# A change to a kernel

A Trainium2 kernel in raw Bass. Each change is traced through the code before it is run; then its result is given, and at the end why.

## The inputs

From the reference program:

~~~python
D_MODEL = 1024
BATCH = 1
SEQ = 256
DEPTH = 1
CHUNK = 64
CONV_K = 4
GDN_HEADS = D_MODEL // 128
GDN_DK = 128
GDN_DV = 128
GDN_QK = GDN_HEADS * GDN_DK
GDN_V = GDN_HEADS * GDN_DV
GDN_CONV_CH = 2 * GDN_QK + GDN_V
SSD_P = 64
SSD_HEADS = D_MODEL // SSD_P
SSD_G = 2
SSD_N = 128
SSD_INNER = SSD_HEADS * SSD_P
SSD_BC = SSD_G * SSD_N
SSD_CONV_CH = SSD_INNER + 2 * SSD_BC
MIX_WIDTH = GDN_V + SSD_INNER
IN_WIDTH = GDN_CONV_CH + GDN_V + 2 * GDN_HEADS + SSD_INNER + SSD_CONV_CH + SSD_HEADS
N_EXPERTS = 32
TOP_K = 4
D_FF = D_MODEL
SWIGLU_ALPHA = 1.702
SWIGLU_LIMIT = 7.0
EXPERT_BLOCK = 128
EPS = 1e-6
_first_inputs = first_inputs
_narrow_inputs = first_inputs
NSA_HEADS = 8
NSA_KV_GROUPS = 2
NSA_HEADS_PER_GROUP = NSA_HEADS // NSA_KV_GROUPS
NSA_HEAD_DIM = 64
CMP_BLOCK = 32
CMP_STRIDE = 16
CMP_RATIO = CMP_BLOCK // CMP_STRIDE
CMP_HIDDEN = 256
SLC_BLOCK = 64
SLC_TOPK = 16
WINDOW = 512
Q_BLOCK = 128
GLA_HEADS = 4
GLA_KEY_DIM = 64
GLA_VAL_DIM = 128
GLA_RANK = 16
def setup_inputs(seed=0):
    out = dict(first_inputs(seed))
    for name, value in second_inputs(seed + 1).items():
        if name != "x":
            out[name + "_2"] = value
    return out
def setup_inputs(seed=0):
    import zlib
    import numpy as np
    out = dict(_drawn_inputs(seed))
    spreads = {}
    factors = {'ssd_d': 8.0,
     'g_mix_2': 8.0,
     'cmp_pos_k_2': 38.218,
     'cmp_w1_k_2': 4.803,
     'cmp_b1_k_2': 64.0,
     'cmp_w2_k_2': 4.559,
     'cmp_b2_k_2': 64.0,
     'cmp_pos_v_2': 33.275,
     'cmp_b1_v_2': 33.64,
     'cmp_b2_v_2': 33.611,
     'gla_b_a_2': 8.0,
     'gla_norm_g_2': 8.0,
     'g_ffn_2': 5.455,
     'b_grp_2': 64.0,
     'b_exp_2': 24.296,
     'g_final_2': 8.287}
    for name, (base, spread) in spreads.items():
        noise = np.random.default_rng([zlib.crc32(name.encode()), seed]).standard_normal(out[name].shape)
        drawn = base * np.exp(spread * noise) if base else spread * noise
        out[name] = jnp.asarray(drawn.astype(out[name].dtype))
    for name, factor in factors.items():
        out[name] = (out[name] * factor).astype(out[name].dtype)
    return out
~~~

## The kernel

This version passes the check below. Parts that the changes do not touch are left out, as marked.

~~~python
import concourse.bass as bass
from concourse import mybir
from contextlib import ExitStack
import math
F32 = mybir.dt.float32
I32 = mybir.dt.int32
ALU = mybir.AluOpType
ACT = mybir.ActivationFunctionType
X_AXIS = mybir.AxisListType.X
P = 128
D = 1024
T = 2
KD = D // P
# ... lines 14 to 17 left out
NE = 32
CAP = 64
CAP2 = 32
QUAD = 4
ESLOTS = 8
class Chain:
    def __init__(self, eng, sem):
        self.eng, self.sem, self.n = eng, sem, 0
    def __call__(self, ins):
        ins.then_inc(self.sem, 1)
# ... lines 28 to 32 left out
def program(nc, a, out):
    V, A, G, M = nc.vector, nc.scalar, nc.gpsimd, nc.tensor
# ... lines 35 to 38 left out
    def sem(name):
        if cleared:
            given.append(cleared.pop(0))
        else:
            made.append(ctx.enter_context(nc.semaphore(name)))
            given.append(made[-1])
        return given[-1]
    def recycle(sems):
        with nc.Block() as block:
            @block.sync
            def _(sp):
# ... lines 50 to 52 left out
            def _(pool):
# ... lines 54 to 56 left out
            def _(act):
# ... lines 58 to 61 left out
    ident = sb("ident", [P, P])
    tri_le = sb("tri_le", [P, P])
    tri_lt = sb("tri_lt", [P, P])
    ones = sb("ones", [P, P])
# ... lines 66 to 74 left out
    arena = sb("arena", [P, 25600])
    ps = ctx.enter_context(nc.psum_tensor("ps", [P, 8, 512], F32))
    def ar(at, *dims):
        n = math.prod(dims)
        assert at + n <= 25600, (at, dims)
        v = arena[:, at:at + n]
        if len(dims) == 1:
            return v
        names = "abcd"[:len(dims)]
        pat = f"p ({' '.join(names)}) -> p {' '.join(names)}"
        return v.rearrange(pat, **dict(zip(names, dims)))
# ... lines 86 to 89 left out
    x_res = ar(0, T, D)
    mix = ar(2048, T, 2 * D)
    c_v, c_a, c_g = Chain(V, sem("vector_order")), Chain(A, sem("scalar_order")), Chain(G, sem("gpsimd_order"))
    def vv(ins):
        return c_v(ins)
# ... lines 95 to 100 left out
    def rep(ap, n):
        return ap.unsqueeze(1).to_broadcast([ap.shape[0], n] + list(ap.shape[1:]))
# ... lines 103 to 106 left out
    tmp2 = folds[:, 76:76 + 2 * NE].rearrange("p (t e) -> p t e", t=T)
# ... lines 108 to 236 left out
    def conv_unit(dve, u, src, dst, tap0, bias0, ready, taken, taps):
# ... lines 238 to 243 left out
        for s in (1, 2, 3):
            ins = V.scalar_tensor_tensor(dst(u)[:, s:T * P], src[:, 0:T * P - s], w[3 - s], dst(u)[:, s:T * P],
# ... lines 246 to 248 left out
            else:
                ins.then_inc(taken, 1)
    with nc.Block() as block:
        @block.sync
        def _(sp):
# ... lines 254 to 257 left out
            sp.dma_start(x_res, a["x"][0].rearrange("(t p) d -> p t d", p=P)).then_inc(s_x, 16)
# ... lines 259 to 271 left out
        def _(pool):
# ... lines 273 to 277 left out
            G.memset(ones[:, :], 1.0).then_inc(s_const, 1)
# ... lines 279 to 310 left out
        def _(pe):
# ... lines 312 to 327 left out
            M.transpose(ps[:, 7, 0:32], rowsC[0:32, :], ident[0:32, 0:32]).then_inc(s_first, 1)
# ... lines 329 to 341 left out
            for u in range(8):
                if u == 2:
                    pe.wait_ge(s_hk, 4)
                if u == 4:
                    pe.wait_ge(s_rows, 48)
                    M.transpose(ps[:, 7, 64:160], rowsA[0:96, :], ident[0:96, 0:96])
                    M.transpose(ps[:, 7, 160:220], rowsB[0:60, :], ident[0:60, 0:60]).then_inc(s_first, 1)
# ... lines 349 to 387 left out
        def _(act):
# ... lines 389 to 400 left out
            for t in range(T):
                A.activation(hn[:, t, :], x_res[:, t, :], ACT.Square, accum_out=ss[:, t:t + 1]).then_inc(s_ss, 1)
# ... lines 403 to 429 left out
        def _(dve):
# ... lines 431 to 433 left out
            for t in range(T):
                V.tensor_scalar(hn[:, t, :], x_res[:, t, :], rstd[:, t:t + 1], None, ALU.mult).then_inc(s_h, 1)
# ... lines 436 to 504 left out
    with nc.Block() as block:
        @block.sync
        def _(sp):
# ... lines 508 to 510 left out
        def _(pool):
            G.memset(ones128, float(P)).then_inc(s_on, 1)
# ... lines 513 to 518 left out
        def _(pe):
# ... lines 520 to 596 left out
        def _(act):
# ... lines 598 to 611 left out
            def squares(t):
                act.wait_ge(s_yg, t + 1)
                for g in range(2):
                    A.activation(ysq[:, 512 * g:512 * g + 512], yb[:, 512 * g:512 * g + 512], ACT.Square,
                                 accum_out=gss[:, g:g + 1]).then_inc(s_var3, 1)
# ... lines 617 to 653 left out
        def _(dve):
# ... lines 655 to 657 left out
            def pair_exponents(t, q):
# ... lines 659 to 662 left out
                for h in range(8):
                    ins = V.scalar_tensor_tensor(dmat[:, 8 * q + h, :], ps[:, 6 + h // 4, (h % 4) * P:(h % 4 + 1) * P],
                                                 acum[:, 8 * q + h:8 * q + h + 1], neg_u, ALU.subtract, ALU.add)
                ins.then_inc(s_dx, 1)
# ... lines 667 to 670 left out
            def operands(t):
# ... lines 672 to 676 left out
                for g in range(2):
                    ins = V.tensor_tensor(abc[:, 8 * g:8 * g + 8, :], dmat[:, 8 * g:8 * g + 8, :],
                                          rep(cbT[:, g, :], 8), ALU.mult)
                ins.then_inc(s_m3, 1)
            def outputs(t):
                vv(V.tensor_tensor(sqh, xh, bcast(heads[:, 48:64], SP_), ALU.mult))
                dve.wait_ge(s_y3, t + 1)
                ins = V.tensor_tensor(yb, ysq, banks(6, 2, 1024), ALU.add)
                if t == 0:
                    ins.then_inc(s_y3t, 1)
# ... lines 687 to 789 left out
    s_h2 = sem("second_normed_ready")
    s_h2T = sem("second_normed_transposed")
    s_h2Tt = sem("second_normed_transposed_taken")
    s_lp, s_lpt = sem("router_partial_logits"), sem("router_partial_logits_taken")
    s_lg = sem("router_logits_ready")
    s_nm = sem("router_max_ready")
    s_el = sem("router_exponentials")
    s_rk = sem("ranks_ready")
    s_tab1 = sem("first_slots_and_gates_ready")
    s_bdn = sem("down_bias_loaded")
    s_iota = sem("columns_numbered")
    s_one1, s_xg1 = sem("experts1_onehot_ready"), sem("experts1_gathered")
    s_bs1, s_GTt1 = sem("experts1_bias_selector_ready"), sem("experts1_gated_transposed_taken")
    s_y21 = sem("experts1_result_taken")
    s_bgu = sem("gate_up_biases_loaded")
    MAXP = T * P // CAP
    NI = MAXP * NE + 2
    slot_of = ar(13600, T, NI)
    gate_of = ar(13600 + T * NI, T, NI)
    iota_row = sb("iota_row", [P, 2, CAP])
    MAXP2 = T * P // CAP2
    NI2 = NE + QUAD
    slot_of2, gate_of2 = ar(13600, T, NI2), ar(13600 + T * NI2, T, NI2)
    iota_all = masks[:, 0:T, :].rearrange("p a b -> p (a b)")
    passes = sb("passes", [1, 1], I32)
# ... lines 815 to 827 stand in the diff
    sel = small[:, 64:128].rearrange("p (t e) -> p t e", t=T)
    m8 = small[:, 160:176].rearrange("p (t e) -> p t e", t=T)
    nm = small[:, 176:178]
    s1 = small[:, 178:179]
    gs = small[:, 180:182]
# ... lines 833 to 843 stand in the diff
        vv(V.tensor_scalar(cmax[:, 1:2], cmax[:, 0:1], float(cap), 1.0, ALU.is_gt, ALU.add))
        for b in range(2, T * P // cap):
            vv(V.scalar_tensor_tensor(cmax[:, 1:2], cmax[:, 0:1], float(b * cap), cmax[:, 1:2], ALU.is_gt, ALU.add))
        vv(V.tensor_copy(passes[0:1, 0:1], cmax[0:1, 1:2]))
    def select_first(l, m8, sel, tmp):
        n = l.shape[1]
        vv(V.max(m8, l))
        vv(V.tensor_scalar(tmp, l, m8[:, 0:1], None, ALU.is_equal))
        cum = scratch_cum[:, 0:n]
        vv(V.tensor_tensor_scan(cum, ones[:, 0:n], tmp, 0.0, ALU.mult, ALU.add))
        vv(V.scalar_tensor_tensor(sel, cum, 1.0, tmp, ALU.is_le, ALU.mult))
    def later_tables(pool, s_tables):
        gg(G.memset(slot_of[:, :, NI - 2:NI], -1.0))
# ... lines 857 to 860 left out
        for b in range(1, MAXP):
            gg(G.tensor_scalar(slot_of[:, :, b * NE:(b + 1) * NE], tmp2, -1.0 - b * CAP, None, ALU.add))
    def first_ranks(rank_bank):
        M.matmul(ps[:, rank_bank, 0:32], tri_lt[:, :], sel[:, 0, :], start=True, stop=True, skip_group_check=True)
        M.matmul(ps[:, rank_bank, 32:64], ones[:, :], sel[:, 0, :], start=False, stop=False, skip_group_check=True)
        M.matmul(ps[:, rank_bank, 64:96], ones[:, :], sel[:, 0, :], start=False, stop=False, skip_group_check=True)
# ... lines 867 to 872 stand in the diff
                     start=True, stop=False, skip_group_check=True)
    def expert_slot(n, k, w):
        if n < SLOTS:
            return slot(n, k, w)
        return ar(14336 + SLOT * (n - SLOTS), k, w)
    def spare_slot(pieces, k, w):
        rows = []
# ... lines 880 to 883 left out
    class ExpertLoads:
        def __init__(self, name, chunks, count, per_done, unroll, most, spare=()):
            self.name, self.chunks, self.count, self.per_done, self.unroll, self.most = name, chunks, count, per_done, unroll, most
            self.turn = count * unroll
# ... lines 888 to 893 left out
        def load(self, sp, item, j):
            src, k, w = self.chunks(item + j // self.count)[j % self.count]
            n = (j - self.shift) % ESLOTS
            sp.dma_start(expert_slot(n, k, w), src).then_inc(self.full[n], 16)
        def load_first(self, sp, slots):
            for n, freed, count in slots:
                sp.wait_ge(freed, count)
                src, k, w = self.chunks(n // self.count)[n % self.count]
                if n < ESLOTS:
                    sp.dma_start(expert_slot(n, k, w), src).then_inc(self.full[n], 16)
                else:
                    row = 0
                    for at, size in self.spare[n - ESLOTS]:
                        sp.dma_start(ar(at, size // w, w), src[:, row:row + size // w, :]).then_inc(self.spare_full[n - ESLOTS], 16)
                        row += size // w
# ... lines 909 to 944 left out
    halves = [slice(CAP * j, CAP * (j + 1)) for j in range(2)]
    def by_stripe(v):
        return v.rearrange("p (k q) -> p q k", k=KD)
# ... lines 948 to 955 left out
    loads1 = ExpertLoads("experts1", gate_up_down, 6, 1, 4, MAXP, [((0, 2048), (4096, 2048))])
    bias_all, bias_dn = ar(24064, 512), ar(23040, 512)
    bsel1 = [masks[:, 2 + 2 * i:4 + 2 * i, :].rearrange("p a b -> p (a b)").rearrange("p (s c) -> p s c", s=4) for i in range(2)]
    onehot1, GT1, y21 = ar(12800, T, P), ar(13312, T, P), ar(11776, 512)
    lgp = ar(12288, T, P)
    def make_onehot(onehot, slots, pair, ready):
        for t in range(T):
            for j in range(2):
                ins = V.tensor_scalar(onehot[:, t, halves[j]], iota_row[:, 0, :], slots(t, pair * 2 + j), None, ALU.is_equal)
        ins.then_inc(ready, 1)
    def gather_half(x_tok, onehot, half, bank, ready):
        for k4 in range(4):
            k = 4 * half + k4
            for t in range(T):
                last = M.matmul(ps[:, bank, k4 * P:(k4 + 1) * P], x_tok[:, t, k * P:(k + 1) * P],
                                onehot[:, t, :], start=(t == 0), stop=(t == T - 1))
        last.then_inc(ready, 1)
    def first_slot_of(t, i):
        return slot_of[:, t, i:i + 1]
    def any_slot_of(t, i):
        return slot_of[:, t, bass.ds(i, 1)]
# ... lines 977 to 990 left out
    with nc.Block() as block:
        @block.sync
        def _(sp):
# ... lines 994 to 1000 left out
            sp.dma_start(rw, a["router_w"][0].rearrange("(p k) e -> p k e", p=P)).then_inc(s_n2, 16)
            ra.load(sp, len(ra.chunks))
            loads1.load_first(sp, [(2, s_ada, 12), (3, s_mixg, 2), (4, s_mixg, 2), (5, s_mixg, 2), (0, s_wout, 7), (1, s_wout, 8)])
            sp.wait_ge(s_h2, 2)
            for g in range(4):
                sp.dma_start(bias_all[32 * g:32 * g + 32, :], b_gu[:, 512 * g:512 * g + 512]).then_inc(s_bgu, 16)
            loads1.load_first(sp, [(6, s_h2, 2), (7, s_lp, 2), (8, s_lp, 2)])
        @block.gpsimd
        def _(pool):
            for s in over:
                pool.sem_clear(s)
            for t in range(T):
                pool.wait_ge(s_L, t + 1)
                pool.wait_ge(s_lc, t + 1)
                G.tensor_tensor(LM[t][:, :, 0:HB], Lm[t][:, :, HB:P], rep(masks[:, 0, 0:HB], GH), ALU.mult).then_inc(s_lm, 1)
            for i, (lv, t, g) in enumerate(STEPS):
# ... lines 1017 to 1022 left out
                G.tensor_tensor(diagonal(LM[t], g), Lm[t][:, 4 * g:4 * g + 4, HB:P],
                                rep(masks[:, lv, 0:HB], 4), ALU.mult).then_inc(s_lm, 1)
                if i in (3, 7):
                    pool.wait_ge(s_qk, i // 4 + 1)
                    G.tensor_tensor(qkd[i // 4], qkd[i // 4], rep(tri_le[:, :], GH), ALU.mult).then_inc(s_qm, 1)
                if i in (11, 15):
# ... lines 1029 to 1031 left out
                    G.tensor_tensor(zz, zz, rep(gng, GH), ALU.mult).then_inc(s_zg, 1)
            G.iota(iota_row[:, :, :], pattern=[[0, 2], [1, CAP]], base=0, channel_multiplier=0,
                   allow_small_or_imprecise_dtypes=True).then_inc(s_iota, 1)
            pool.wait_ge(s_nm, 2)
            later_tables(pool, s_tab1)
        @block.tensor
        def _(pe):
            def toks(t):
                return slice(t * P, (t + 1) * P)
            def decay_rows(t, b):
                for h in range(GH):
                    last = M.matmul(cell(b, h), gbc[t][:, h, :], tri_le[:, :], start=(h % 4 == 0), stop=False, skip_group_check=True)
                return last
            def decay_columns(t, b):
                for g in range(2):
                    last = M.matmul(ps[:, b + g, :], tri_le[:, :], bcast(dec[:, t, 4 * g:4 * g + 4], P), start=False, stop=True,
                                    skip_group_check=True)
# ... lines 1049 to 1133 left out
            def beside(piece):
# ... lines 1135 to 1150 left out
                elif kind == "spread":
# ... lines 1152 to 1156 left out
                    M.matmul(ps[:, 7, :], ones[:, :], mod_parts[j % 2]).then_inc(s_comb, 1)
# ... lines 1158 to 1194 left out
            def mixed_transposes(t):
# ... lines 1196 to 1198 left out
                for k in range(KD):
                    last = M.transpose(ps[:, 6 + k // 4, (k % 4) * P:(k % 4 + 1) * P], mix[:, t, k * P:(k + 1) * P], ident[:, :])
# ... lines 1201 to 1214 left out
            def normed_transposes(t):
                pe.wait_ge(s_h2, t + 1)
                for k in range(KD):
                    last = M.transpose(ps[:, (2, 6)[t] + k // 4, (k % 4) * P:(k % 4 + 1) * P],
                                       h2[:, t, k * P:(k + 1) * P], ident[:, :])
                last.then_inc(s_h2T, 1)
            def partial_logits(t):
# ... lines 1222 to 1226 left out
                last.then_inc(s_lp, 1)
            def router_logits(t):
                pe.wait_ge(s_lpt, t + 1)
                M.matmul(ps[:, 5 + 2 * t, 0:NE], lgp[:, t, :], pick[:, 0:NE]).then_inc(s_lg, 1)
            normed_transposes(0)
            start_from_residual(0)
# ... lines 1233 to 1247 stand in the diff
        @block.scalar
        def _(act):
            for t in range(T):
                A.activation(gbc[t], bcast(dec[:, t, 0:8], P), ACT.Copy, scale=-1.0).then_inc(s_gbc, 1)
# ... lines 1252 to 1314 left out
            for t in range(T):
# ... lines 1316 to 1318 left out
                act.wait_ge(s_lp, t + 1)
# ... lines 1320 to 1324 left out
        def _(dve):
# ... lines 1326 to 1331 left out
            def start_inverse(t):
                dve.wait_ge(s_lm, t + 1)
                V.tensor_tensor(Xi[t][:, :, 0:HB], rep(ident2, GH), LM[t][:, :, 0:HB], ALU.subtract).then_inc(s_xi, 1)
# ... lines 1335 to 1404 left out
            def squares(t):
                dve.wait_ge(s_osq, t + 1)
                V.tensor_reduce(oss[:, t, :], LM[t], X_AXIS, ALU.add).then_inc(s_oss, 1)
            def gated(t, b):
                dve.wait_ge(s_or, t + 1)
                vv(V.reciprocal(oss[:, t, :], oss[:, t, :]))
# ... lines 1411 to 1425 left out
            def norm(t):
                vv(V.tensor_tensor(h2w[t], x_res[:, t, :], mods[:, 2, :], ALU.mult))
                dve.wait_ge(s_rt2, t + 1)
                vv(V.reciprocal(ss2[:, t:t + 1], ss2[:, t:t + 1]))
                V.scalar_tensor_tensor(by_stripe(h2[:, t, :]), h2w[t].rearrange("p (q k) -> p q k", k=KD), ss2[:, t:t + 1],
                                       mods[:, 1, :].rearrange("p (q k) -> p q k", k=KD), ALU.mult, ALU.add).then_inc(s_h2, 1)
            def route(t):
                dve.wait_ge(s_lg, t + 1)
                vv(V.tensor_tensor(lg[:, t, :], ps[:, 5 + 2 * t, 0:NE], rb, ALU.add))
                select_top(dve, lg[:, t, :], 4, m8[:, t, :], sel[:, t, :], tmpe, s1)
                V.tensor_scalar(nm[:, t:t + 1], m8[:, t, 0:1], -1.0, None, ALU.mult).then_inc(s_nm, 1)
            add_projected(0)
            norm(0)
            add_projected(1)
# ... lines 1440 to 1448 stand in the diff
            vv(V.reciprocal(gs, gs))
            V.tensor_tensor(gate_of[:, :, 0:NE], gate_of[:, :, 0:NE], bcast(gs, NE), ALU.mult).then_inc(s_tab1, 1)
            pass_count(4, CAP)
# ... lines 1452 to 1456 left out
    def experts(loads, x_tok):
# ... lines 1458 to 1463 left out
        onehot, gated, GT, bsel = onehot1, ar(13056, T, P), GT1, bsel1
        name, s_done = loads.name, loads.s_done
        s_one, s_xg, s_bs, s_GTt, s_y2 = s_one1, s_xg1, s_bs1, s_GTt1, s_y21
# ... lines 1467 to 1477 left out
        with nc.Block() as block:
            @block.sync
            def _(sp):
# ... lines 1481 to 1492 left out
            def _(pool):
                G.memset(bias_dn[halves[1], :], 0.0).then_inc(s_b64, 1)
                gg(G.tensor_copy(g2s[halves[0], :], mods[halves[0], 3, 0:512]))
                G.tensor_copy(g2s[halves[1], :], mods[halves[1], 3, 512:1024]).then_inc(s_g2, 1)
# ... lines 1497 to 1502 left out
            def _(pe):
                def scatter():
                    for t in range(T):
                        for j in range(2):
                            last = M.matmul(ps[:, 2 * t + j, :], GT[halves[j], t, :], y2[halves[j], :], start=False, stop=False,
                                            skip_group_check=True)
# ... lines 1509 to 1573 left out
                M.matmul(ps[:, 7, 0:P], ident[:, :], ident[:, :]).then_inc(s_GT, 1)
            @block.scalar
            def _(act):
# ... lines 1577 to 1595 left out
            def _(dve):
# ... lines 1597 to 1600 left out
                with dve.Fori(0, n) as p:
                    with dve.Fori(0, NE // UN) as q:
                        for u in range(UN):
# ... lines 1604 to 1610 left out
                            for t in range(T):
                                ins = V.tensor_scalar(gated[:, t, :], iota_row.rearrange("p a b -> p (a b)"), slot_of[:, t, bass.ds(i, 1)],
                                                      gate_of[:, t, bass.ds(i, 1)], ALU.is_equal, ALU.mult)
                            ins.then_inc(s_gat, 1)
# ... lines 1615 to 1627 left out
    kept = [c_v.sem, c_a.sem, c_g.sem, s_bdn, s_bgu, s_one1, s_xg1, s_bs1, s_GTt1, s_y21, loads1.s_done] + loads1.full + loads1.spare_full
# ... lines 1629 to 1662 left out
    count = len(given)
# ... lines 1664 to 1667 left out
    B = 11856
# ... lines 1669 to 1672 left out
    S = (ar(B + 3072, 1024), ar(B + 4096, 1024))
# ... lines 1674 to 1696 left out
    ss3 = small[:, 230:232]
    NH, NG, DH, NCB = 8, 2, 64, 15
# ... lines 1699 to 1720 left out
    s_rk = sem("keys_roped")
# ... lines 1722 to 1766 left out
    LH, LK, LV, LR, SUB = 4, 64, 128, 16, 16
# ... lines 1768 to 1775 left out
    one_row, ba, refs = slab(4, 3584, T * P), slab(4, 3840, 2), slab(4, 3842, 2, NSUB)
    ST, osq2 = ar(B + 3072, LH, 384), ar(B + 4608, 512)
    lng, lrows = ar(B + 12016, LH * LV), ar(B + 12528, P)
    silu_r = ar(24576, T, 512)
# ... lines 1780 to 1786 stand in the diff
    gsel = small[:, 272:288].rearrange("p (t e) -> p t e", t=T)
    gexp = small[:, 288:296].rearrange("p (t e) -> p t e", t=T)
    gm8 = small[:, 296:312].rearrange("p (t e) -> p t e", t=T)
# ... lines 1790 to 1821 left out
    s_oTt = sem("gla_outputs_transposed_taken")
    s_mxr = sem("mixed2_ready")
    s_mxT = sem("mixed2_transposed")
# ... lines 1825 to 1831 stand in the diff
    s_lp2, s_lpt2 = sem("router2_partial_logits"), sem("router2_partial_logits_taken")
    s_l11 = sem("router2_logits_ready")
    s_one2, s_xg2 = sem("experts2_onehot_ready"), sem("experts2_gathered")
# ... lines 1835 to 1839 left out
    s_k11 = sem("ranks2_ready")
    s_iota2 = sem("places_numbered")
    s_slot2 = sem("first_slots2_ready")
# ... lines 1843 to 1846 left out
    def gate_up_down2(q):
        quad = [QUAD * q + e for e in range(QUAD)]
# ... lines 1849 to 1851 left out
    loads2 = ExpertLoads("experts2", gate_up_down2, 3 * QUAD, 2, 2, MAXP2,
                         [((10752, 2048), (24576, 1024), (22720, 1024)), ((0, 2048), (4096, 2048))])
    quads = [slice(CAP2 * e, CAP2 * (e + 1)) for e in range(QUAD)]
    def quad_onehot(onehot, slots, first, ready):
        V.tensor_tensor(onehot.rearrange("p t (e c) -> p t e c", e=QUAD), rep(rep(first, QUAD), T), bcast(slots, CAP2),
                        ALU.is_equal).then_inc(ready, 1)
    FIRST = 6
    UNIT_BANKS = (4, 5, 0, 1, 2, 3)
    EARLY = [(3, 0, 4), (3, 1, 5), (4, 0, 7)]
    SLOT_UNITS = [(4, 1), (5, 0), (5, 1), (6, 0), (6, 1), (7, 0), (7, 1)]
    LATE = [(8, 0, 7), (8, 1, 6), (9, 0, 7), (9, 1, 6)]
    TAKEN = FIRST + len(EARLY) + len(SLOT_UNITS)
    with nc.Block() as block:
        @block.sync
        def _(sp):
# ... lines 1867 to 1882 left out
            sp.dma_start(rb2_[:, 0:4], row_everywhere(a["b_grp_2"][0])).then_inc(s_p11, 16)
            sp.dma_start(rb2_[:, 4:36], row_everywhere(a["b_exp_2"][0])).then_inc(s_p11, 16)
            sp.dma_start(fgn, row_everywhere(a["g_ffn_2"][0])).then_inc(s_p11, 16)
            rb2.load(sp, 99)
            sp.wait_ge(s_z, 20)
            ends = rb2.last_uses()
            loads2.load_first(sp, [(4, s_ls, NSUB), (5, s_ls, NSUB)] + ends[0:2] + [(8, s_mxT, 2)] + ends[2:4]
                              + [(6, s_n11, 2), (7, s_lp2, 2), (9, s_lp2, 2)])
        @block.gpsimd
        def _(pool):
            G.memset(posi[:, :], 0).then_inc(s_pz, 1)
            for s in spent:
                pool.sem_clear(s)
            G.iota(iota_all, pattern=[[1, T * P]], base=0, channel_multiplier=0,
# ... lines 1897 to 1929 left out
                kt = kt_buf[i % NBUF]
                G.tensor_tensor(kt[:, :, keys], kt[:, :, keys], lk[:, :, keys], ALU.mult).then_inc(s_kd, 1)
            pool.wait_ge(s_p10, 48)
# ... lines 1933 to 1938 stand in the diff
                n = z_width(j)
                for k in ks:
                    last = M.matmul(ps[:, bank, 0:n], uT[:, k, t * P:(t + 1) * P], w[:, k, :], start=(k == 0), stop=(k == KD - 1))
                if ks[-1] == KD - 1:
                    last.then_inc(s_z, 1)
            def doubled(bank, col, t, c0):
                for i in range(2):
                    last = M.matmul(ps[DH * i:DH * i + DH, bank, col:col + P], z[:, t, c0:c0 + DH], ident[:, :])
                return last
            def queries_by_keys(n):
# ... lines 1949 to 1951 left out
                for g, c, r, at, _ in heads_of(n):
                    rows = slice(DH * r, DH * r + DH)
                    keys = kcT[rows, :] if br == 0 else kT2[rows, 2 * (br - 1) + g, 0:Lk]
                    M.matmul(ps[:, b0 + r, at * Lk:(at + 1) * Lk], qT2[rows, 2 * g + c // 2, t * P:(t + 1) * P], keys,
                             start=(at == 0), stop=False, skip_group_check=True)
                for r in range(2):
                    if br == 0:
                        dst, mask = ps[:, b0 + r, 0:4 * DH], cm[:, t, :, :].rearrange("p a b -> p (a b)")
                    else:
                        dst, mask = scores(n)[:, r, :, Lk - P:Lk], rep(caus, k)
                    last = M.matmul(dst, ident[:, :], mask, start=False, stop=True, skip_group_check=True)
                last.then_inc(s_sc, 1)
            def transposes(n):
                t, br, half = UNITS[n]
                s = S[n % 2]
                if br == 0:
                    for c in range(4):
                        last = M.transpose(ps[:, 4, c * P:(c + 1) * P], s[:, c * P:(c + 1) * P], ident[:, :])
# ... lines 1970 to 1991 left out
            M.transpose(ps[:, 7, 0:36], pos_rows[0:36, :], ident[0:36, 0:36]).then_inc(s_pT, 1)
# ... lines 1993 to 2023 left out
            j, t, bank = EARLY[0]
# ... lines 2025 to 2034 left out
            pe.wait_ge(s_rk, 2)
# ... lines 2036 to 2040 left out
            j, t, bank = EARLY[1]
# ... lines 2042 to 2052 left out
            j, t, bank = EARLY[2]
# ... lines 2054 to 2086 left out
            def late_half(h):
                nonlocal wl
                j, t, bank = LATE[h // 2]
# ... lines 2090 to 2097 left out
            for n in range(NU):
# ... lines 2099 to 2117 left out
                if n == 0:
                    pe.wait_ge(s_kct, 1)
                    M.transpose(ps[:, 6, 128:128 + DH], kdup[0:DH, :], ident[0:DH, 0:DH]).then_inc(s_kcT, 1)
# ... lines 2121 to 2173 left out
            def transpose_normed(t):
                pe.wait_ge(s_n11, t + 1)
                for k in range(KD):
                    last = M.transpose(ps[:, 4 + 2 * t + k // 4, (k % 4) * P:(k % 4 + 1) * P], h2b[:, t, k * P:(k + 1) * P], ident[:, :])
                last.then_inc(s_nT, 1)
            def partial_logits(t):
# ... lines 2180 to 2185 left out
                last.then_inc(s_lp2, 1)
            def router_logits(t):
                pe.wait_ge(s_lpt2, t + 1)
                M.matmul(ps[:, 5 + 2 * t, 0:36], lgp2[:, t, :], fold2).then_inc(s_l11, 1)
# ... lines 2190 to 2219 left out
            pe.wait_ge(s_mxTt, 2)
            project_out(0, 1).then_inc(s_po, 1)
            project_out(1, 1).then_inc(s_po, 1)
            transpose_normed(0)
# ... lines 2224 to 2239 stand in the diff
        @block.scalar
        def _(act):
            taken = [0]
            def take_unit(j, t, bank):
# ... lines 2244 to 2246 left out
                A.activation(z[:, t, 512 * j:512 * j + n], ps[:, bank, 0:n], ACT.Copy, scale=ssx[:, 2 + t:3 + t]).then_inc(s_zt2, 1)
            def exponentials(n):
# ... lines 2249 to 2251 left out
                for g, c, r, at, place in heads_of(n):
                    last = A.activation(S[n % 2][:, place * Lk:(place + 1) * Lk], src[:, r, at, :], ACT.Exp,
                                        bias=nmax[:, k * r + at:k * r + at + 1], scale=DH ** -0.5,
                                        accum_out=rsum[:, place:place + 1])
                last.then_inc(s_ex, 1)
            A.activation(squares[:, 1, :], banks(2, 2, D), ACT.Square, accum_out=ssx[:, 1:2]).then_inc(s_fs, 1)
# ... lines 2258 to 2263 left out
            A.activation(squares[:, 0, :], banks(0, 2, D), ACT.Square, accum_out=ssx[:, 0:1]).then_inc(s_fs, 1)
# ... lines 2265 to 2267 left out
            for i, t in enumerate((1, 0)):
                act.wait_ge(s_xr, i + 1)
                act.wait_ge(s_fs, 2 - i)
                A.activation(squares[:, t, :], acc_sb[:, t, :], ACT.Square, accum_out=ssx[:, 2 + t:3 + t]).then_inc(s_fs, 1)
# ... lines 2272 to 2353 left out
            for t in range(T):
                act.wait_ge(s_r11, t + 1)
                aa(A.activation(sq3, x_res[:, t, :], ACT.Square, accum_out=ss3[:, t:t + 1]))
                A.activation(ss3[:, t:t + 1], ss3[:, t:t + 1], ACT.Sqrt, bias=eps_t, scale=1.0 / D).then_inc(s_rt11, 1)
            for t in range(T):
                act.wait_ge(s_nT, t + 1)
# ... lines 2360 to 2362 left out
                act.wait_ge(s_lp2, t + 1)
                A.activation(lgp2[:, t, :], ps[:, 4 + 2 * t, 0:P], ACT.Copy).then_inc(s_lpt2, 1)
            for t in range(T):
                act.wait_ge(s_g11, t + 1)
                A.activation(gexp[:, t, :], lg2[:, t, 0:4], ACT.Exp, bias=gneg[:, t:t + 1]).then_inc(s_e11, 1)
# ... lines 2368 to 2370 left out
        def _(dve):
# ... lines 2372 to 2399 left out
            V.reciprocal(ssx, ssx).then_inc(s_rn, 1)
# ... lines 2401 to 2418 left out
            V.tensor_scalar(x_res[:, 1, :], acc_sb[:, 1, :], ssx[:, 1:2], None, ALU.mult).then_inc(s_acc, 1)
# ... lines 2420 to 2426 left out
            rope_columns(1, C2.KS, NG).then_inc(s_rk, 1)
            dve.wait_ge(s_rk, 1)
# ... lines 2429 to 2431 left out
            for kv in range(2):
                for g in range(NG):
                    for i in range(2):
                        rows = slice(DH * i, DH * i + DH)
                        tokens = cT2[rows, 2 * kv + g, :].rearrange("p (m j i) -> p m j i", j=8, i=2)
                        for jh in range(2):
                            dst = Fc[rows, kv, 8 * jh:8 * jh + 8, 16 * g:16 * g + NCB].rearrange("p j n -> p n j")
                            pos_ = rep(posT[rows, 16 * kv + 8 * jh:16 * kv + 8 * jh + 8], NCB)
                            ins = V.tensor_tensor(dst, tokens[:, jh:jh + NCB, :, i], pos_, ALU.add)
            ins.then_inc(s_F, 1)
            dve.wait_ge(s_zt2, 6)
            vv(rope_columns(0, C2.KW, NG))
            rope_columns(1, C2.KW, NG).then_inc(s_rk, 1)
            b_ = absx
            for n, (t, br, half) in enumerate(UNITS):
# ... lines 2447 to 2463 left out
                if n == 7:
# ... lines 2465 to 2474 left out
                    for hp in range(2):
                        ins = V.tensor_tensor(bex[:, hp, :].rearrange("p (n s) -> p n s", s=SUB),
                                              b_[:, hp, :].rearrange("p (n s) -> p n s", s=SUB), bcast(refs[:, hp, :], SUB), ALU.subtract)
                    ins.then_inc(s_lb, 1)
# ... lines 2479 to 2497 left out
                if n == 0:
# ... lines 2499 to 2504 left out
                    V.tensor_copy(kdup.rearrange("p (a d) -> p a d", a=2), rep(kc_, 2)).then_inc(s_kct, 1)
# ... lines 2506 to 2511 left out
            for i in range(NSUB):
# ... lines 2513 to 2516 left out
                for hp in range(2):
                    at = 256 - SUB * (i + 1) + keys.start
                    ins = V.scalar_tensor_tensor(kt[:, hp, keys], b_[:, hp, keys], refs[:, hp, i:i + 1],
                                                 negcap[:, at:at + keys.stop - keys.start], ALU.subtract, ALU.max)
                ins.then_inc(s_ke, 1)
# ... lines 2522 to 2524 left out
            for h in range(LH):
                ins = V.tensor_tensor(ST[:, h, 0:P], ps[:, 4 + h % 2, 256 * (h // 2):256 * (h // 2) + P], tri_le[:, :], ALU.mult)
            ins.then_inc(s_lm2, 1)
            for h in range(LH):
                V.tensor_copy(ST[:, h, P:2 * P], ps[:, 4 + h % 2, 256 * (h // 2) + P:256 * (h // 2) + 2 * P])
                ins = V.tensor_tensor(ST[:, h, 2 * P:3 * P], ps[:, 2 + h % 2, P * (h // 2):P * (h // 2) + P], tri_le[:, :], ALU.mult)
            ins.then_inc(s_lm2, 1)
# ... lines 2532 to 2535 left out
            def sum_squares(t):
                dve.wait_ge(s_osq, t + 1)
                V.tensor_reduce(lss[:, t, :], osq2.rearrange("p (h v) -> p h v", h=LH), X_AXIS, ALU.add).then_inc(s_lsq, 1)
            def gate_outputs(t):
                dve.wait_ge(s_lrt, t + 1)
                vv(V.reciprocal(lss[:, t, :], lss[:, t, :]))
# ... lines 2542 to 2549 left out
                V.tensor_tensor(mx[:, t, :], mx[:, t, :], zb, ALU.add).then_inc(s_mxr, 1)
            def add_residual(t):
                dve.wait_ge(*((s_pw, 1), (s_po, 2))[t])
# ... lines 2553 to 2566 stand in the diff
                vv(V.tensor_scalar(gexpm[:, t, :], gsel[:, t, 0:4], BIG, -BIG, ALU.mult, ALU.add))
                vv(V.tensor_tensor(lgm[:, t, :].rearrange("p (g e) -> p g e", g=4),
                                   lg2[:, t, 4:36].rearrange("p (g e) -> p g e", g=4), bcast(gexpm[:, t, :], 8), ALU.add))
                select_top(dve, lgm[:, t, :], 2, m8[:, t, :], sel[:, t, :], tmpe, s1)
                V.tensor_scalar(nm[:, t:t + 1], m8[:, t, 0:1], -1.0, None, ALU.mult).then_inc(s_m11, 1)
# ... lines 2572 to 2582 left out
            mix_branches(0)
            mix_branches(1)
            vv(V.memset(lg8, -BIG))
            add_residual(0)
# ... lines 2587 to 2599 stand in the diff
            vv(V.tensor_tensor(gate_of2[:, :, 0:NE], gate_of2[:, :, 0:NE], sel, ALU.mult))
            vv(V.tensor_reduce(gs, gate_of2[:, :, 0:NE], X_AXIS, ALU.add))
            vv(V.tensor_tensor(gs, gs, gsum, ALU.mult))
            vv(V.reciprocal(gs, gs))
            vv(V.tensor_tensor(gate_of2[:, :, 0:NE], gate_of2[:, :, 0:NE], bcast(gs, NE), ALU.mult))
            vv(V.tensor_copy(gate_of2[:, :, NE:NI2], gate_of2[:, :, 0:QUAD]))
            vv(V.tensor_scalar(slot_of2[:, :, NE:NI2], slot_of2[:, :, 0:QUAD], -float(CAP2), None, ALU.add))
            pass_count(4, CAP2)
# ... lines 2608 to 2617 left out
    def expert_quads(loads, x_tok):
        KH = 4
        NQ = NE // QUAD
        xgT, sg, y, yT = ar(7168, KD, P), ar(8192, 512), ar(8704, KH, P), ar(9216, KH, P)
        onehot, gated, GT, y2 = onehot2, ar(13056, T, P), GT2, y22
        name, s_done = loads.name, loads.s_done
        s_one, s_xg, s_GTt, s_y2 = s_one2, s_xg2, s_GTt2, s_y22
# ... lines 2625 to 2632 left out
        with nc.Block() as block:
            @block.sync
            def _(sp):
# ... lines 2636 to 2641 left out
            def _(pe):
# ... lines 2643 to 2646 left out
                def scatter(done=None):
                    for t in range(T):
                        for d in range(2):
                            last = M.matmul(ps[:, 2 * t + d, :], GT[:, t, :], y2[:, d, :], start=False, stop=False,
                                            skip_group_check=True)
# ... lines 2652 to 2702 left out
            def _(act):
# ... lines 2704 to 2724 left out
                for t in range(T):
                    act.wait_ge(s_fs, t + 1)
                    aa(A.activation(fin[:, t, :], banks(2 * t, 2, D), ACT.Square, accum_out=ss3[:, t:t + 1]))
                    A.activation(ss3[:, t:t + 1], ss3[:, t:t + 1], ACT.Sqrt, bias=eps_t, scale=1.0 / D).then_inc(s_rt13, 1)
            @block.vector
            def _(dve):
                n = dve.value_load(passes[0:1, 0:1], min_val=1, max_val=MAXP2)
                with dve.Fori(0, n) as p:
                    with dve.Fori(0, NQ) as q:
# ... lines 2734 to 2736 left out
                        V.tensor_tensor(gated.rearrange("p t (e c) -> p t e c", e=QUAD),
                                        onehot.rearrange("p t (e c) -> p t e c", e=QUAD),
                                        bcast(gate_of2[:, :, bass.ds(q * QUAD, QUAD)], CAP2), ALU.mult).then_inc(s_gat, 1)
# ... lines 2740 to 2746 left out
                for t in range(T):
                    dve.wait_ge(s_rt13, t + 1)
                    vv(V.reciprocal(ss3[:, t:t + 1], ss3[:, t:t + 1]))
                    V.scalar_tensor_tensor(fin[:, t, :], banks(2 * t, 2, D), ss3[:, t:t + 1], gfin, ALU.mult, ALU.mult).then_inc(s_f13, 1)
# ... lines 2751 to 2765 left out
~~~

## The check

Each version is built for the chip and then run in the instruction-level simulator with its race detector on. The run must end, and the outputs must be finite and agree with the reference within bounds. A version can fail by a data race, a semaphore race, a deadlock, NaN or inf, wrong values, a read of memory that it has not written, or a refusal by the build. The simulator fills memory that was never written with NaN and refuses most reads of bytes that still belong to an earlier tile. The race detector takes semaphore waits and drains, with what follows from them, as order. Queue order serves between TensorE's matmuls and transposes, except in the row-tile case below; on another engine it does not order a compute instruction's write after an earlier compute instruction's read, whatever the distance. It also counts as data races, when nothing orders them, two engines on one PSUM bank and 32-partition quadrant, reads included; two matmuls from different row tiles of one tiling mode into one bank and quadrant; and two Pool instructions in which different Q7 cores both read or both write the same 16 partitions, the cores being counted from each operand's start partition. A wait on an engine's compute instruction covers its earlier compute instructions. Most reads of SBUF or PSUM bytes last written under another tensor's name are refused, padding included.

## Change 1, to the kernel above

~~~diff
--- before.py
+++ after.py
@@ -815,13 +815,11 @@
     def select_top(dve, l, k, m8, sel, tmp, s1):
         n = l.shape[1]
         vv(V.max(m8, l))
-        vv(V.tensor_scalar(sel, l, m8[:, k - 1:k], None, ALU.is_gt))
+        vv(V.tensor_scalar(sel, l, m8[:, k - 1:k], 0.0, ALU.is_gt, ALU.add, accum_out=s1))
         vv(V.tensor_scalar(tmp, l, m8[:, k - 1:k], None, ALU.is_equal))
-        vv(V.tensor_reduce(s1, sel, X_AXIS, ALU.add))
-        vv(V.tensor_scalar(s1, s1, -1.0, float(k), ALU.mult, ALU.add))
         cum = scratch_cum[:, 0:n]
-        vv(V.tensor_tensor_scan(cum, ones[:, 0:n], tmp, 0.0, ALU.mult, ALU.add))
-        vv(V.scalar_tensor_tensor(tmp, cum, s1, tmp, ALU.is_le, ALU.mult))
+        vv(V.tensor_tensor_scan(cum, ones[:, 0:n], tmp, s1, ALU.mult, ALU.add))
+        vv(V.scalar_tensor_tensor(tmp, cum, float(k), tmp, ALU.is_le, ALU.mult))
         vv(V.tensor_tensor(sel, sel, tmp, ALU.add))
     scratch_cum = small[:, 470:502]
     lg = small[:, 0:64].rearrange("p (t e) -> p t e", t=T)
@@ -833,11 +831,12 @@
     cmax = small[:, 184:186]
     tmpe = small[:, 192:224]
     ss2 = small[:, 224:226]
-    def first_slots(dve, rank_bank, s_rank, s_slot, table):
+    def first_slots(dve, rank_bank, s_rank, s_slot):
         dve.wait_ge(s_rank, 1)
         V.scalar_tensor_tensor(tmp2, ps[:, rank_bank, 0:64].rearrange("p (t e) -> p t e", t=T), 1.0, sel,
                                ALU.add, ALU.mult).then_inc(s_slot, 1)
         dve.wait_ge(s_slot, 1)
+    def number_slots(table):
         vv(V.tensor_scalar(table[:, :, 0:NE], tmp2, -1.0, None, ALU.add))
     def pass_count(rank_bank, cap):
         vv(V.tensor_reduce(cmax[:, 0:1], ps[:, rank_bank, 64:96], X_AXIS, ALU.max))
@@ -867,6 +866,9 @@
     def second_ranks(rank_bank):
         M.matmul(ps[:, rank_bank, 32:64], tri_lt[:, :], sel[:, 1, :], start=False, stop=True, skip_group_check=True)
         return M.matmul(ps[:, rank_bank, 64:96], ones[:, :], sel[:, 1, :], start=False, stop=True, skip_group_check=True)
+    def keep_multiplying(count, bank):
+        for _ in range(count):
+            M.matmul(ps[:, bank, :].rearrange("p (a b) -> p a b", a=4), ident[:, :], rep(ident[:, :], 4))
     def start_from_residual(t):
         for d in range(2):
             M.matmul(ps[:, 2 * t + d, :], ident[:, :], x_res[:, t, 512 * d:512 * d + 512],
@@ -1233,15 +1235,16 @@
             pe.wait_ge(s_n2, 48)
             pe.wait_ge(s_res, 4)
             partial_logits(0)
-            start_from_residual(1)
             normed_transposes(1)
             router_logits(0)
             partial_logits(1)
             router_logits(1)
             pe.wait_ge(s_nm, 1)
             first_ranks(4)
+            start_from_residual(1)
             pe.wait_ge(s_nm, 2)
             second_ranks(4).then_inc(s_rk, 1)
+            keep_multiplying(1, 6)
             pe.wait_ge(s_one1, 1)
             for half in range(2):
                 gather_half(h2, onehot1, half, 6 + half, s_xg1)
@@ -1440,9 +1443,13 @@
             norm(1)
             route(0)
             route(1)
-            first_slots(dve, 4, s_rk, s_tab1, slot_of)
+            first_slots(dve, 4, s_rk, s_tab1)
             dve.wait_ge(s_iota, 1)
-            make_onehot(onehot1, first_slot_of, 0, s_one1)
+            for t in range(T):
+                for j in range(2):
+                    ins = V.tensor_scalar(onehot1[:, t, halves[j]], iota_row[:, 0, :], 1.0, tmp2[:, t, j:j + 1], ALU.add, ALU.is_equal)
+            ins.then_inc(s_one1, 1)
+            number_slots(slot_of)
             dve.wait_ge(s_el, 2)
             vv(V.tensor_tensor(gate_of[:, :, 0:NE], gate_of[:, :, 0:NE], sel, ALU.mult))
             vv(V.tensor_reduce(gs, gate_of[:, :, 0:NE], X_AXIS, ALU.add))
@@ -1780,7 +1787,7 @@
     lss = small[:, 236:244].rearrange("p (t h) -> p t h", t=T)
     oT_gla, mx, mT = ar(B + 5120, 4, T * P), ar(B, T, D), ar(7200, KD, T * P)
     rw2, rb2_, fgn = ar(B + 9216, KD, 64), ar(B + 12656, 36), ar(B + 9728, D)
-    h2b, h2bT, sq3, xg3, lgp2 = ar(2048, T, D), ar(4096, KD, T * P), ar(B + 3072, D), ar(B + 4096, D), ar(B + 2048, T, P)
+    h2b, h2bT, sq3, lgp2 = ar(2048, T, D), ar(4096, KD, T * P), ar(B + 3072, D), ar(B + 2048, T, P)
     onehot2, GT2, y22 = ar(12800, T, P), ar(13312, T, P), ar(9728, 2, 512)
     lg2 = small[:, 388:460].rearrange("p (t e) -> p t e", t=T)
     lg8 = small[:, 256:272].rearrange("p (t e) -> p t e", t=T)
@@ -1825,7 +1832,9 @@
     s_mxTt = sem("mixed2_transposed_taken")
     s_r11 = sem("residual3_added")
     s_rt11 = sem("norm3_roots")
-    s_n11 = sem("norm3_ready")
+    s_n11 = sem("norm3_weighted")
+    s_rc11 = sem("norm3_reciprocals")
+    s_h2n = sem("norm3_ready")
     s_nT = sem("norm3_transposed")
     s_nTt = sem("norm3_transposed_taken")
     s_rwz = sem("router2_weights_cleared")
@@ -1933,6 +1942,10 @@
             pool.wait_ge(s_lr, 2)
             for t in range(T):
                 G.tensor_tensor(silu_r[:, t, :], silu_r[:, t, :], lng, ALU.mult).then_inc(s_lg, 1)
+            for t in range(T):
+                pool.wait_ge(s_nT, t + 1)
+                pool.wait_ge(s_rc11, t + 1)
+                G.tensor_scalar(h2b[:, t, :], h2b[:, t, :], ss3[:, t:t + 1], None, ALU.mult).then_inc(s_h2n, 1)
         @block.tensor
         def _(pe):
             def unit(j, t, bank, w, ks=range(KD)):
@@ -2224,16 +2237,19 @@
             start_from_residual(0)
             pe.wait_ge(s_p11, 80)
             partial_logits(0)
-            pe.wait_ge(s_r11, 2)
-            start_from_residual(1)
             transpose_normed(1)
             router_logits(0)
             partial_logits(1)
             router_logits(1)
+            pe.wait_ge(s_r11, 2)
+            start_from_residual(1)
             pe.wait_ge(s_m11, 1)
             first_ranks(4)
+            keep_multiplying(3, 6)
             pe.wait_ge(s_m11, 2)
             second_ranks(4).then_inc(s_k11, 1)
+            keep_multiplying(1, 6)
+            pe.wait_ge(s_h2n, 2)
             pe.wait_ge(s_one2, 1)
             for half in range(2):
                 gather_half(h2b, onehot2, half, 6 + half, s_xg2)
@@ -2553,14 +2569,14 @@
                 V.tensor_tensor(x_res[:, t, :], x_res[:, t, :], banks(2 + 4 * t, 2, D), ALU.add).then_inc(s_r11, 1)
             def norm(t):
                 dve.wait_ge(s_r11, t + 1)
-                vv(V.tensor_tensor(xg3, x_res[:, t, :], fgn, ALU.mult))
+                V.tensor_tensor(by_stripe(h2b[:, t, :]), x_res[:, t, :].rearrange("p (q k) -> p q k", k=KD),
+                                fgn.rearrange("p (q k) -> p q k", k=KD), ALU.mult).then_inc(s_n11, 1)
                 dve.wait_ge(s_rt11, t + 1)
-                vv(V.reciprocal(ss3[:, t:t + 1], ss3[:, t:t + 1]))
-                V.tensor_scalar(by_stripe(h2b[:, t, :]), xg3.rearrange("p (q k) -> p q k", k=KD), ss3[:, t:t + 1],
-                                None, ALU.mult).then_inc(s_n11, 1)
+                V.reciprocal(ss3[:, t:t + 1], ss3[:, t:t + 1]).then_inc(s_rc11, 1)
             def route(t):
                 dve.wait_ge(s_l11, t + 1)
-                vv(V.tensor_tensor(lg2[:, t, :], ps[:, 5 + 2 * t, 0:36], rb2_, ALU.add))
+                dve.wait_ge(s_rc11, t + 1)
+                vv(V.scalar_tensor_tensor(lg2[:, t, :], ps[:, 5 + 2 * t, 0:36], ss3[:, t:t + 1], rb2_, ALU.mult, ALU.add))
                 vv(V.tensor_copy(lg8[:, t, 0:4], lg2[:, t, 0:4]))
                 select_first(lg8[:, t, :], gm8[:, t, :], gsel[:, t, :], tmpe[:, 0:8])
                 V.tensor_scalar(gneg[:, t:t + 1], gm8[:, t, 0:1], -1.0, None, ALU.mult).then_inc(s_g11, 1)
@@ -2587,13 +2603,13 @@
             dve.wait_ge(s_p11, 80)
             norm(0)
             add_residual(1)
-            dve.wait_ge(s_n11, 1)
             norm(1)
             route(0)
             route(1)
-            first_slots(dve, 4, s_k11, s_slot2, slot_of2)
+            first_slots(dve, 4, s_k11, s_slot2)
             dve.wait_ge(s_iota2, 1)
-            quad_onehot(onehot2, slot_of2[:, :, 0:QUAD], iota_all[:, 0:CAP2], s_one2)
+            quad_onehot(onehot2, tmp2[:, :, 0:QUAD], iota_all[:, 1:CAP2 + 1], s_one2)
+            number_slots(slot_of2)
             dve.wait_ge(s_e11, 2)
             vv(V.tensor_reduce(gsum, gexp, X_AXIS, ALU.add))
             dve.wait_ge(s_e12, 2)
~~~

### Trace

1. Hunks in diff order.
 - `select_top`: `tensor_scalar` gains op1 add and `accum_out=s1`. The reduce and the affine step go, the scan starts from `s1`, and the compare uses `float(k)`.
 - `first_slots` loses its table write, which becomes `number_slots(table)`.
 - New `keep_multiplying(count, bank)` writes a whole PSUM bank.
 - First PE block: `start_from_residual(1)` (banks 2, 3, reads `x_res`) moves from after `partial_logits(0)` to after `first_ranks(4)`. One `keep_multiplying(1, 6)` is added.
 - First DVE block: `onehot1` is made from `tmp2` and `iota_row + 1`, and `number_slots(slot_of)` follows.
 - `xg3` is dropped. Semaphores `s_rc11` and `s_h2n` are new.
 - Pool: two in-place scalings of `h2b`.
 - Second PE block: `start_from_residual(1)` with its wait moves behind `router_logits(1)`. `keep_multiplying(3, 6)` and `(1, 6)` are added, and so is a wait on `s_h2n`.
 - `norm` writes unscaled `h2b`; `route` multiplies by `ss3`.
 - Second DVE block: the `s_n11` wait is removed, and the onehot comes from `tmp2` and `iota_all[:, 1:CAP2 + 1]`.

2. `select_top` arithmetic. The old code kept ties whose running count satisfied `cum <= k - s1`. Now cum starts at `s1`, so `s1 + count <= k`. With k = 4 and three elements above the threshold, s1 = 3, the first tie gives 4 <= 4 and is kept, and the second gives 5 and is dropped. Both forms agree. `s1` is `small[:, 178:179]`, an SBUF [P, 1] operand of the scan, and the `vv` around each instruction keeps the accumulator output ahead of the scan. The Trainium skill's VectorE page warns that a statistic read by the very next DVE instruction is stale without a semaphore; the increment is there through `vv`, whose waiting body is left out at lines 28 to 32.

3. First-pair onehot. `tmp2 = (rank + 1) * sel`, so an unselected token has 0 and rank 0 has 1. `iota_row[:, 0, :]` runs 0 to 63, and plus 1.0 it is 1 to 64. Rank 0 hits column 0, rank 63 hits column 63, rank 64 gives 65 and hits nothing, and 0 hits nothing. The old pair 0 read `slot_of[:, t, j]`, that is `tmp2 - 1` at the same j. `first_slots` ends with `dve.wait_ge(s_slot, 1)`, so tmp2 is settled. The operands are one immediate and one [P, 1] pointer, both legal.

4. `number_slots(slot_of)` now comes later. It writes columns 0 to 31. The Pool's printed writes go to `NI - 2:NI` and from `b * NE` with b >= 1, hence columns 32 on: disjoint. tmp2 is only read by both engines. No conflict among the printed lines.

5. `keep_multiplying` on bank 6, first block. Earlier users are `normed_transposes(1)`, at `(2, 6)[1] + k // 4`, banks 6 and 7, and presumably the partial logits, whose lines are left out. `router_logits(1)` waits `s_lpt` at 2 before these matmuls, and ACT takes the partial logits of t = 1 after its copies out of the transposes. In the second block the bank is printed: ACT reads `ps[:, 4 + 2 * t, 0:P]`, bank 6 for t = 1, and increments `s_lpt2`, which `router_logits(1)` awaits at 2. DVE's `add_residual(1)` reads banks 6 and 7 before `s_n11` reaches 2. The router logits lie in bank 7, not 6. `rep(ident, 4)` is [128, 4, 128], 512 columns, one bank. The later gather starts its own groups there. Nothing stands against it.

6. The moved `start_from_residual(1)`, PSUM side. It writes banks 2 and 3. In the first block `normed_transposes(0)` used them and was taken by the end of `partial_logits(0)`; later is no worse. Between `first_ranks(4)` and `second_ranks(4)` it touches other banks than 4, so bank 4's bits stay.

7. The moved `start_from_residual(1)`, SBUF side. It reads `x_res[:, t, 512 * d:512 * d + 512]` with t = 1, and `x_res = ar(0, T, D)`, so the bytes are arena columns 1024 to 2047. Who overwrites these? The SP queue issues `loads1.load_first(sp, [(6, s_h2, 2), (7, s_lp, 2), (8, s_lp, 2)])`. For n = 8, not below ESLOTS = 8, the else branch takes `self.spare[0]`, and loads1 was built with `[((0, 2048), (4096, 2048))]`. The first piece is `ar(0, size // w, w)` with size 2048: arena columns 0 to 2047, which is all of `x_res`. The only wait before that DMA that concerns the PE from `partial_logits(0)` on is `sp.wait_ge(s_lp, 2)`.

8. What does `s_lp` at 2 cover? Its increments come from `last.then_inc(s_lp, 1)` in `partial_logits`, so the second is the last matmul of `partial_logits(1)`. Old order: partial(0), start_from_residual(1), normed_transposes(1), router(0), partial(1). The residual matmuls stood in front, so waiting on the later TensorE instruction covered them. New order: partial(0), normed_transposes(1), router(0), partial(1), router(1), wait `s_nm` 1, first_ranks, start_from_residual(1). The residual matmuls now stand behind the increment. The SP is released when partial(1) ends, while the PE still has to wait for `s_lpt` 2 and `s_nm` 1, that is, for an ACT copy and DVE's `route(0)`. No other printed wait of the SP after that point depends on the PE's moved matmuls. The weight DMA into columns 0 to 2047 and the PE's read of columns 1024 to 2047 are unordered.

9. Could the spare slot be later than it looks? Slot 8 is in that very list, and list order merely puts slot 7's DMA ahead of it on the queue. Nothing closes it.

10. Second block, same question. loads2's spare list has `((0, 2048), (4096, 2048))` as entry 1, slot 9, loaded by `(9, s_lp2, 2)`. `start_from_residual(1)` has moved behind `partial_logits(1)` and `router_logits(1)`, so `s_lp2` at 2 no longer covers its read of `x_res`. This is the same fault again.

11. Remaining places. `norm` writes `h2b` unscaled; the PE transposes after `s_n11`; the Pool waits `s_nT` t + 1 and `s_rc11` t + 1 before scaling in place, so its write follows the PE's read and it sees the finished `ss3`. The gather waits `s_h2n` 2. Router logits are linear, and `route` multiplies them by `ss3` before the bias, giving the same values. `iota_all[:, 1:33]` holds 1 to 32 against `tmp2`, consistent with step 3. GPSIMD reads only SBUF here.

12. Weighing. The arithmetic changes and the Pool scaling hold on the printed lines. The moved residual matmuls lose the cover that `s_lp` and `s_lp2` gave against the expert weight loads into `x_res`. The first occurrence is in the first router block and stands on every schedule, since no chain of waits links the two accesses. Wrong sums could follow if the DMA lands early, but the race detector should report the unordered read and write first. Forecast: a data race on arena columns 1024 to 2047.

Verdict before the run: it fails with a data race (chance of passing: 4 in 100).

### Result

The version failed with a data race.

~~~text
RaceCondition: Single-core race (core 0)
READ(arena) without proper synchronization with prior op WRITE(arena) that updates experts1_spare0_full to 16, but this READ only waited on experts1_spare0_full >= 0. The prior op is SDMA packets on HWDGE queue of SP (qSPDynamicHW) engines 0,1,2,3,4,5,6,7,8,9,10,11,12,13,14,15 (#61 on engine 0).
Prior Instruction I-1599 :  SP DMACopy wait:S[router_partial_logits]>=2 out=[dt.float32@arena_set:[[25600, 128], [1, 2048]]] in=[dt.float32@in_moe_w_gu_set+2105344:[[16384, 128], [1, 2048]]] queue=qSPDynamicHW mode=Copy oob_is_err=True cce_op=AluOpType.bypass single_packet=False ant_dge_precooked=True  update:S[experts1_spare0_full]+=16
Current Instruction I-2832 :  PE Matmult out=[dt.float32@ps_set+1024:[[4096, 128], [1, 512]]] in=[dt.float32@arena_set+1024:[[25600, 128], [1, 512]], dt.float32@ident_set:[[128, 128], [1, 128]]] start_tensor_calc=True stop_tensor_calc=False tile_size=(128, 128) tile_position=(0, 0) 
~~~

## Trying a fix

Steps 7, 8 and 10 found this fault: I-1599 is slot 8's first piece, released by `router_partial_logits` at 2, and I-2832 reads columns 1024 to 1535. Waiting for `s_rk` and `s_k11` covers the moved matmuls. Likewise, early `s_n11` no longer covers ACT's `sq3`, likely under slot 6; `s_rc11` does.

~~~diff
--- before.py
+++ after.py
@@ -1007,5 +1007,5 @@
             for g in range(4):
                 sp.dma_start(bias_all[32 * g:32 * g + 32, :], b_gu[:, 512 * g:512 * g + 512]).then_inc(s_bgu, 16)
-            loads1.load_first(sp, [(6, s_h2, 2), (7, s_lp, 2), (8, s_lp, 2)])
+            loads1.load_first(sp, [(6, s_h2, 2), (7, s_lp, 2), (8, s_rk, 1)])
         @block.gpsimd
         def _(pool):
@@ -1897,5 +1897,5 @@
             ends = rb2.last_uses()
             loads2.load_first(sp, [(4, s_ls, NSUB), (5, s_ls, NSUB)] + ends[0:2] + [(8, s_mxT, 2)] + ends[2:4]
-                              + [(6, s_n11, 2), (7, s_lp2, 2), (9, s_lp2, 2)])
+                              + [(6, s_rc11, 2), (7, s_lp2, 2), (9, s_k11, 1)])
         @block.gpsimd
         def _(pool):
~~~

`second_ranks(4)` follows both residual copies in TensorE order, so its increment covers their reads of `x_res` before the spare slots are filled. `s_rc11` at 2 follows both waits on `s_rt11`, and with them the ACT writes of `sq3`. None of these counts needs the delayed loads, so no waiting cycle appears. The left-out slot addresses, and earlier users of the `h2b` columns that are now written sooner, remain the risk. Chance of passing: 84 in 100.

The patched version passed the check.

The run confirms that the reported race is gone and that no other fault shows; the patched version was not run on a chip. The patch cures the fault but orders more than needed: slots 8 and 9 also wait for `second_ranks(4)`, hence for `route(1)`, which the read of `x_res` does not need. By the check's rule on waits, an increment on the last residual matmul would cover that read. The slot 9 and slot 6 edits are unproven alone, and slot 6's overlap was a guess at left-out addresses.

## Why change 1 failed

The deciding rule is from the check: a wait on an engine's compute instruction covers its earlier compute instructions, not its later ones. Before the change both residual matmuls stood ahead of `partial_logits(1)`, so `s_lp` and `s_lp2` at 2 covered their reads.

A chip could be harmed too (not run): the Trainium skill's DMA page says that any semaphore wait for a DMA happens on the issuing sequencer before dispatch, and the one here can be met before the read. Wrong sums could follow.

The trace in hindsight. The forecast was right; steps 7 and 8 decided it and hold. Step 10's second fault, slot 9 on `s_lp2`, was not run alone. Step 11 left out slot 6: in its wait `(6, s_n11, 2)`, `s_n11` now fires before the `s_rt11` wait, so ACT's Square of t = 1 into `sq3` is no longer covered. That slot 6 overlaps such bytes is likely, its address being left out. Steps 2, 4, 5, 6, 7 and 11 leaned on left-out lines: the rest of the `Chain` call behind `vv`, part of `later_tables`, the partial logits of both blocks, and, for step 7's "only wait", what raises the SP's other semaphores such as `s_wout`.

To carry over. When an access is moved later on its queue, or a semaphore's increment is moved earlier, look up every wait that frees the bytes for a DMA or another engine. Check that the access is still ordered before the increment that the wait counts, or that another chain of waits orders the two accesses.
